# A change to a kernel

A Trainium2 kernel in Tile for eight cores. Each change is traced through the code before it is run; then its result is given, and at the end why.

## The inputs

From the reference program:

~~~python
D_MODEL = 1024
BATCH = 1
SEQ = 128
DEPTH = 1
DEC_BATCH = 1
DEC_SEQ = 512
PAST_LEN = 128
GRID_W = 64
HEAD_DIM = 64
ATTN_DIM = D_MODEL // 2
N_HEADS = ATTN_DIM // HEAD_DIM
N_KV = 2
KV_GROUP = N_HEADS // N_KV
KV_DIM = N_KV * HEAD_DIM
CONV_DIM = D_MODEL - ATTN_DIM
CONV_WIDTH = 3
D_FF = -(-(8 * D_MODEL) // (3 * 256)) * 256
IN_DIM = ATTN_DIM + 2 * KV_DIM + 3 * CONV_DIM
ROT_PAIRS = HEAD_DIM // 4
ROPE_THETA = 10000.0
Q_BLOCK = 128
RMS_EPS = 1e-6
kernel_name = "hymba_diffusion_prefix_step"
_drawn_inputs = setup_float32
def setup_float32(seed: int = 0) -> dict:
    key = jax.random.key(0)
    ks = jax.random.split(key, 20)
    f = jnp.float32
    nrm = lambda k, shape, s: jax.random.normal(k, shape, f) * s
    return {
        "x_prompt": nrm(ks[0], (BATCH, SEQ, D_MODEL), 1.0),
        "x_sample": nrm(ks[1], (DEC_BATCH, DEC_SEQ, D_MODEL), 1.0),
        "c": nrm(ks[2], (DEC_BATCH, D_MODEL), 1.0),
        "cache_k": nrm(ks[3], (DEC_BATCH, DEPTH, PAST_LEN, N_KV, HEAD_DIM), 1.0),
        "cache_v": nrm(ks[4], (DEC_BATCH, DEPTH, PAST_LEN, N_KV, HEAD_DIM), 1.0),
        "c_ctx": nrm(ks[5], (D_MODEL,), 1.0),
        "norm_mix": 1.0 + nrm(ks[6], (DEPTH, D_MODEL), 0.02),
        "norm_ffn": 1.0 + nrm(ks[7], (DEPTH, D_MODEL), 0.02),
        "w_ada": nrm(ks[8], (DEPTH, D_MODEL, 6 * D_MODEL), 0.5 * D_MODEL ** -0.5),
        "b_ada": nrm(ks[9], (DEPTH, 6 * D_MODEL), 0.02),
        "w_in": nrm(ks[10], (DEPTH, D_MODEL, IN_DIM), D_MODEL ** -0.5),
        "q_norm": 1.0 + nrm(ks[11], (DEPTH, HEAD_DIM), 0.02),
        "k_norm": 1.0 + nrm(ks[12], (DEPTH, HEAD_DIM), 0.02),
        "conv_w": nrm(ks[13], (DEPTH, CONV_WIDTH, CONV_DIM), CONV_WIDTH ** -0.5),
        "attn_out_norm": 1.0 + nrm(ks[14], (DEPTH, ATTN_DIM), 0.02),
        "conv_out_norm": 1.0 + nrm(ks[15], (DEPTH, CONV_DIM), 0.02),
        "w_out": nrm(ks[16], (DEPTH, D_MODEL, D_MODEL), D_MODEL ** -0.5),
        "w_gate_up": nrm(ks[17], (DEPTH, D_MODEL, 2 * D_FF), D_MODEL ** -0.5),
        "w_down": nrm(ks[18], (DEPTH, D_FF, D_MODEL), D_FF ** -0.5),
    }
def setup_float32(seed=0):
    import zlib
    import numpy as np
    out = dict(_drawn_inputs(seed))
    spreads = {}
    factors = {'norm_mix': 2.856,
     'norm_ffn': 8.0,
     'q_norm': 8.0,
     'k_norm': 3.159,
     'attn_out_norm': 8.0,
     'conv_out_norm': 8.0}
    for name, (base, spread) in spreads.items():
        noise = np.random.default_rng([zlib.crc32(name.encode()), seed]).standard_normal(out[name].shape)
        drawn = base * np.exp(spread * noise) if base else spread * noise
        out[name] = __import__('jax').numpy.asarray(drawn.astype(out[name].dtype))
    for name, factor in factors.items():
        out[name] = (out[name] * factor).astype(out[name].dtype)
    return out
def setup_inputs():
    return {k: jnp.asarray(v).astype(jnp.bfloat16) for k, v in setup_float32(0).items()}
~~~

## The kernel

This version passes the check below. Parts that the changes do not touch are left out, as marked.

~~~python
import numpy as np
import ml_dtypes
import concourse.bass as bass
from concourse import mybir
BF = mybir.dt.bfloat16
F32 = mybir.dt.float32
AF = mybir.ActivationFunctionType
OP = mybir.AluOpType
AX = mybir.AxisListType
EPS = 1e-6
R8 = ("core_a", "core_b", "hbm")
def input_shard_spec():
    return {
        "c": (None, R8),
        "c_ctx": (R8,),
        "w_ada": (None, R8, None),
        "w_down": (None, R8, None),
        "conv_w": (None, None, R8),
        "cache_k": (None, None, None, "core_a", None),
        "cache_v": (None, None, None, "core_a", None),
    }
def _rope():
# ... lines 23 to 28 left out
    C = np.stack([c, c], axis=2).reshape(4, 128, 64).transpose(1, 0, 2)
    S = np.stack([-s, s], axis=2).reshape(4, 128, 64).transpose(1, 0, 2)
    return np.ascontiguousarray(np.stack([C, S], axis=1)).reshape(128, 512).astype(np.float32)
ID, BD, ON, SEL = 0, 128, 256, 384
NCONST = SEL + 64
# ... lines 34 to 43 left out
FT = [(0, 128), (128, 128), (256, 96)]
GRP = [(0, 0, 16), (1, 16, 32), (1, 48, 32)]
def kernel(tc, ins, outs):
    nc = tc.nc
    V, A, P, T, SY = nc.vector, nc.scalar, nc.gpsimd, nc.tensor, nc.sync
    d_const = nc.inline_tensor(_consts(), name="cst")
    d_rope = nc.inline_tensor(_rope(), name="ropet")
    with tc.sbuf_pool(name="sb", bufs=1) as sb, tc.psum_pool(name="ps", bufs=1) as pp:
        def t_(shape, name, dt=BF, tag=None):
            return sb.tile(shape, dt, name=name, tag=tag or name)
        def ps(shape, bank, dt=F32):
            return pp.tile(shape, dt, name=f"ps{bank}", tag=f"b{bank}")
        m1a = t_([128, 8, 32], "m1a", F32)
        m2a = t_([128, 8, 64], "m2a", F32)
        mg = [t_([128, 8, w], f"mg{i}") for i, (_, _, w) in enumerate(GRP)]
        h2r = [t_([128, 8, 8, w], f"h2r{i}") for i, (_, _, w) in enumerate(GRP)]
        rv = [t_([128, w // 16, 1024], f"rv{i}") for i, (_, _, w) in enumerate(GRP)]
        gall = t_([96, 8, 1024], "gall")
        shared = [m1a, m2a, *mg, *h2r, *rv, gall]
        with tc.collective(replica_groups=[list(range(8))], shared_outs=[s[:] for s in shared],
                           sems=16) as cc, tc.manual_schedule():
            sems = list(cc.sems)
            def send(dst, src, **kw):
                s = sems.pop(0)
                n = cc.remote_dma_broadcast_einops(dst, src, remote_sem=s, **kw)
                return lambda: cc.wait_inc(s, n, acquire=[dst])
            ct = t_([128, 2], "ct")
            cst = t_([128, NCONST], "cstt")
            vec = t_([56, 128], "vec")
            vec2 = t_([19, 128], "vec2")
            with nc.allow_non_contiguous_dma(reason="tiny column loads"):
                A.dma_start(out=ct[:, 0:1], in_=ins["c_ctx"][:].unsqueeze(1))
                A.dma_start(out=ct[:, 1:2], in_=ins["c"][0, :].unsqueeze(1))
            wa = t_([128, 2048], "wa", tag="sh1")
            x = t_([128, 5, 1024], "x")
            SY.dma_start(out=wa[:], in_=ins["w_ada"][0, :, 0:2048])
            A.dma_start(out=cst[:], in_=d_const[:])
            SY.dma_start(out=vec[0:48, :], in_=ins["b_ada"][0].rearrange("(a b) -> a b", b=128))
            SY.dma_start(out=vec[48:56, :], in_=ins["norm_mix"][0].rearrange("(a b) -> a b", b=128))
            A.preload_act_table_set("natural_log_exp_and_others")
            SY.dma_start(out=x[:, 0, :], in_=ins["x_prompt"][0])
            SY.dma_start(out=x[:, 1:3, :], in_=ins["x_sample"][0, 0:256].rearrange("(j p) n -> p j n", p=128))
            pid = SY.partition_id()
            grp = pid // 4
            win = ins["w_in"][0].rearrange("(k p) n -> p k n", p=128)
            wqkv = t_([128, 8, 3, 64], "wqkv")
            wkvo = t_([128, 8, 2, 64], "wkvo")
            wc = t_([128, 8, 3, 64], "wc")
            rtab = t_([128, 2, 4, 64], "rtab", F32)
            gk = t_([128, 2, 64], "gk")
            ck = t_([128, 64], "ck")
            vaug = t_([128, 6, 128], "vaug")
            xo = t_([80, 1024], "xo")
            wa2 = t_([128, 4096], "wa2")
            wo = t_([128, 8, 1024], "wo")
            wgu = t_([128, 8, 2, 352], "wgu")
            wg_d = ins["w_gate_up"][0].rearrange("(k p) n -> p k n", p=128)
            wd = t_([128, 3, 1024], "wd")
            kTa = t_([64, 6, 128], "kTa")
            qTa = t_([64, 5, 128], "qTa")
            def loads_0():
                SY.dma_start(out=x[:, 3:5, :], in_=ins["x_sample"][0, 256:512].rearrange("(j p) n -> p j n", p=128))
                SY.dma_start(out=wqkv[:, :, 0, :], in_=win[:, :, bass.ds(pid * 64, 64)])
                SY.dma_start(out=wqkv[:, :, 1, :], in_=win[:, :, bass.ds(grp * 64 + 512, 64)])
                SY.dma_start(out=wqkv[:, :, 2, :], in_=win[:, :, bass.ds(grp * 64 + 640, 64)])
            def loads_1():
                for t in range(3):
                    SY.dma_start(out=wc[:, :, t, :], in_=win[:, :, bass.ds(pid * 64 + (768 + 512 * t), 64)])
                SY.dma_start(out=rtab[:], in_=d_rope[:].rearrange("a (b c d) -> a b c d", b=2, c=4))
                SY.dma_start(out=gk[:, 0, :], in_=ins["q_norm"][0].partition_broadcast(128))
                SY.dma_start(out=gk[:, 1, :], in_=ins["k_norm"][0].partition_broadcast(128))
                SY.dma_start(out=vec2[0:8, :], in_=ins["norm_ffn"][0].rearrange("(a b) -> a b", b=128))
                SY.dma_start(out=vec2[8:16, 0:64], in_=ins["attn_out_norm"][0].rearrange("(a b) -> a b", b=64))
                SY.dma_start(out=vec2[8:16, 64:128], in_=ins["conv_out_norm"][0].rearrange("(a b) -> a b", b=64))
                SY.dma_start(out=vec2[16:19, 0:64], in_=ins["conv_w"][0])
                SY.dma_start(out=vec2[16:19, 64:128], in_=ins["conv_w"][0])
                SY.dma_start(out=ck[:], in_=ins["cache_k"][0, 0, :, 0, :])
                SY.dma_start(out=vaug[:, 4, 0:64], in_=ins["cache_v"][0, 0, :, 0, :])
                for q in range(2):
                    SY.dma_start(out=wa2[:, q * 2048:2048 + q * 2048], in_=ins["w_ada"][0, :, 2048 + q * 2048:4096 + q * 2048])
                SY.dma_start(out=wkvo[:, :, 0, :], in_=win[:, :, bass.ds(grp * -64 + 576, 64)])
                SY.dma_start(out=wkvo[:, :, 1, :], in_=win[:, :, bass.ds(grp * -64 + 704, 64)])
                SY.dma_start(out=xo[0:16, :], in_=ins["x_prompt"][0, bass.ds(pid * 16, 16), :])
                for h in range(2):
                    SY.dma_start(out=xo[16 + 32 * h:48 + 32 * h, :], in_=ins["x_sample"][0, bass.ds(pid * 32 + 256 * h, 32), :])
                SY.dma_start(out=wo[0:64], in_=ins["w_out"][0, 0:512, :].rearrange("(r p) n -> p r n", p=64))
                SY.dma_start(out=wo[64:128], in_=ins["w_out"][0, 512:1024, :].rearrange("(r p) n -> p r n", p=64))
            def loads_2():
                for t in range(2):
                    SY.dma_start(out=wgu[:, :, t, :], in_=wg_d[:, :, bass.ds(pid * 352 + 2816 * t, 352)])
            def loads_3():
                for f, (o, n) in enumerate(FT):
                    SY.dma_start(out=wd[0:n, f, :], in_=ins["w_down"][0, o:o + n, :])
# ... lines 137 to 141 left out
            ident = cst[:, ID:ID + 128]
            def keep_warm(n, bank):
                pt = ps([128, 512], bank)
                for _ in range(n):
                    T.matmul(pt[:], warm[:, 0:128], warm[:], start=True, stop=True)
            def rsqrt(out, src, tmp, scale=1.0):
                A.activation(tmp, src, AF.Ln, scale=scale, bias=eps[0:src.shape[0], :])
                A.activation(out, tmp, AF.Exp, scale=-0.5)
# ... lines 150 to 162 left out
            def ada_bias():
# ... lines 164 to 167 left out
                for o in (8, 32):
                    V.tensor_scalar(b8[:, o:o + 8], b8[:, o:o + 8], 0.125, None, OP.add)
            def ada_send(c0, n, recv, name, w, bank, gate=None):
                pt = ps([128, n, 4], bank)
                for j in range(n):
                    T.matmul(pt[:, j, :], w[:, j * 128:(j + 1) * 128], cs[:].rearrange("p a b -> p (a b)"), start=True, stop=True)
                if c0 == 0:
                    ada_bias()
                part = t_([128, n, 2], name + "p", F32)
                V.tensor_tensor(part[:], pt[:, :, 0:2], b8[:, c0:c0 + n].unsqueeze(2).to_broadcast([128, n, 2]), OP.add)
                V.tensor_tensor(part[:], pt[:, :, 2:4], part[:], OP.add)
                if gate is not None:
                    V.tensor_copy(gate, part[0:1, 0, 0:1])
                return send(recv[:], part[:].rearrange("p a b -> p (a b)"), repeat="R p c -> S p R c")
            def ada_recv(wait, n, recv, name):
                wait()
                m = t_([128, n, 2], name, F32)
                V.tensor_reduce(m[:].rearrange("p a b -> p (a b)"), recv[:].rearrange("p r c -> p c r"), AX.X, OP.add)
                return m
            w1 = ada_send(0, 16, m1a, "m1", wa, 6, gate=wc[0:1, 0, 0, 0:1])
            loads_0()
            loads_1()
            ssx = t_([128, 5], "ssx", F32)
            rx = t_([128, 2, 5], "rx", F32)
            dg = t_([128, 5, 128], "dg")
            jk = [t_([128, 1024], f"jk{i}", tag=("tcs", "tss")[i]) for i in range(2)]
            def xnorm(js):
                for j in js:
                    if j in (0, 1, 3):
                        A.activation(jk[0][:], x[:, j, :], AF.Square, accum_out=ssx[:, j:j + 1])
                    else:
                        V.scalar_tensor_tensor(jk[1][:], x[:, j, :], 1.0, x[:, j, :], OP.mult, OP.mult, accum_out=ssx[:, j:j + 1])
                s = slice(js[0], js[-1] + 1)
                rsqrt(rx[:, 0, s], ssx[:, s], rx[:, 1, s], scale=1.0 / 1024)
                for j in js:
                    V.tensor_scalar(dg[:, j, :], ident, rx[:, 0, j:j + 1], None, OP.mult)
            keep_warm(4, 0)
            xnorm([0])
            xnorm([1, 2])
            xnorm([3, 4])
            keep_warm(5, 0)
            m1 = ada_recv(w1, 16, m1a, "m1")
            sh1 = m1[:, 0:8, :]
            a1 = t_([128, 8, 2], "a1", F32)
            V.tensor_tensor(a1[:], m1[:, 8:16, :], nm.unsqueeze(2).to_broadcast([128, 8, 2]), OP.mult)
            def modulate(i, out, src, k, c):
                if i % 2:
                    A.activation(out, src, AF.Identity, bias=sh1[:, k, c:c + 1], scale=a1[:, k, c:c + 1])
                else:
                    V.tensor_scalar(out, src, a1[:, k, c:c + 1], sh1[:, k, c:c + 1], OP.mult, OP.add)
            hP = t_([128, 8, 128], "hP")
            hS = t_([128, 8, 512], "hS")
            for q in range(2):
                pt = ps([128, 4, 128], 6 + q)
                for k in range(4):
                    kk = q * 4 + k
                    T.matmul(pt[:, k, :], x[:, 0, kk * 128:(kk + 1) * 128], dg[:, 0, :], start=True, stop=True)
                for k in range(4):
                    modulate(k, hP[:, q * 4 + k, :], pt[:, k, :], q * 4 + k, 0)
            pP = ps([128, 448], 0)
            pcA = ps([128, 512], 3)
            pU = ps([128, 320], 4)
# ... lines 230 to 232 left out
            gks = t_([128, 2, 64], "gks", F32)
            def half(ap, h):
                r = ap.rearrange("p t (a h i) -> p t a h i", a=2, h=2)
                return r[:, :, :, h, :]
            for h in range(2):
                P.tensor_copy(half(gks[:], h), half(gkf[:], 1 - h))
            CT = t_([128, 4, 2, 64], "CT", F32)
            ST = t_([128, 4, 2, 64], "ST", F32)
            for t in range(2):
                P.tensor_tensor(CT[:, :, t, :], rtab[:, 0], gkf[:, t, :].unsqueeze(1).to_broadcast([128, 4, 64]), OP.mult)
                P.tensor_tensor(ST[:, :, t, :], rtab[:, 1], gks[:, t, :].unsqueeze(1).to_broadcast([128, 4, 64]), OP.mult)
            pq = pp.tile([128, 4, 256], F32, name="pq", tag="b12")
            catT = [t_([128, 8, w], f"catT{i}") for i, (_, _, w) in enumerate(GRP)]
            def conv_z(n, gc, u, name):
                gcs = t_([128, n], name + "g", F32)
                A.copy(gcs[64:128, :], gc)
                z = t_([128, n + 2], name + "z", F32)
                V.memset(z[64:128, 0:1], 0.0)
                V.memset(z[64:128, n + 1:n + 2], 0.0)
                q = n // 2
                for h in range(2):
                    V.tensor_tensor(z[64:128, 1 + q * h:1 + q * h + q], gcs[64:128, q * h:q * h + q], u[64 * h:64 * h + 64, :], OP.mult)
                y = t_([128, n], name + "y", F32)
                A.activation(y[64:128, :], z[64:128, 1:n + 1], AF.Copy, scale=vT2[64:128, 17:18])
                return z, y
            def conv_y(z, y, o, n, gb, dst):
                ys = y[64:128, o:o + n]
                V.scalar_tensor_tensor(ys, z[64:128, o:o + n], vT2[64:128, 16:17], ys, OP.mult, OP.add)
                V.scalar_tensor_tensor(ys, z[64:128, o + 2:o + n + 2], vT2[64:128, 18:19], ys, OP.mult, OP.add)
                V.tensor_tensor(dst[64:128], ys.rearrange("p (s u) -> p s u", s=8), gb.rearrange("p (s u) -> p s u", s=8), OP.mult)
            hts = []
            def trans(k):
                pt = ps([128, 512], 6 + k % 2)
                for j in range(4):
                    T.matmul(pt[:, j * 128:(j + 1) * 128], x[:, j + 1, k * 128:(k + 1) * 128], dg[:, j + 1, :], start=True, stop=True)
                modulate(k, hS[:, k, :], pt[:], k, 1)
            trans(0)
            for k in range(8):
                if k < 7:
                    trans(k + 1)
                if k == 6:
                    w2 = ada_send(16, 32, m2a, "m2", wa2, 5)
                w3 = wqkv[:, k].rearrange("p a b -> p (a b)")
# ... lines 276 to 304 left out
            pkt = ps([64, 6, 128], 6, BF)
            pqt = ps([64, 5, 128], 7, BF)
            T.transpose(pkt[:, 4, :], ck[:], ident)
            A.activation(sqs[:, :, 1, :], pqv[:, :, 1, :], AF.Square)
            V.tensor_reduce(ss[:, 1, :], sqs[:, :, 1, :], AX.X, OP.add)
            A.activation(sqs[:, :, 0, :], pqv[:, :, 0, :], AF.Square)
            rsqrt(rr[:, 0, 1], ss[:, 1], rr[:, 1, 1], scale=1.0 / 64)
            sqp = t_([128, 3, 64], "sqp", F32)
            ssp = t_([128, 3], "ssp", F32)
            rrp = t_([128, 2, 3], "rrp", F32)
            A.activation(sqp[:, 0:2, :].rearrange("p a b -> p (a b)"), pP[:, 0:128], AF.Square)
            def rope(a, sl):
                n = sl.stop - sl.start
                V.tensor_tensor(tcs[:, a, sl], pqv[:, sl, a, :], CT[:, sl, a, :], OP.mult)
                for h in range(2):
                    V.tensor_tensor(half(tss[:, a, sl], h), half(pqv[:, sl, a, :], 1 - h), half(ST[:, sl, a, :], h), OP.mult)
                V.tensor_tensor(tcs[:, a, sl], tcs[:, a, sl], tss[:, a, sl], OP.add)
                V.tensor_tensor(qkr[:, a, sl], tcs[:, a, sl], rr[:, 0, a, sl].unsqueeze(2).to_broadcast([128, n, 64]), OP.mult)
            rope(1, slice(0, 4))
            V.tensor_reduce(ss[:, 0, :], sqs[:, :, 0, :], AX.X, OP.add)
            rsqrt(rr[:, 0, 0], ss[:, 0], rr[:, 1, 0], scale=1.0 / 64)
            V.tensor_reduce(ssp[:, 0:2], sqp[:, 0:2], AX.X, OP.add)
            rsqrt(rrp[:, 0, 0:2], ssp[:, 0:2], rrp[:, 1, 0:2], scale=1.0 / 64)
            qkp = t_([128, 2, 64], "qkp")
            kvo = t_([128, 2, 2, 64], "kvo")
            A.copy(vT2[:], pvt[:])
            V.scalar_tensor_tensor(qkp[:, 1, :], pP[:, 64:128], rrp[:, 0, 1:2], gkf[:, 1, :], OP.mult, OP.mult)
            for j in range(4):
                T.transpose(pkt[:, j, :], qkr[:, 1, j, :], ident)
            T.transpose(pkt[:, 5, :], qkp[:, 1, :], ident)
            A.copy(kTa[:], pkt[:])
            rope(0, slice(0, 2))
            V.scalar_tensor_tensor(qkp[:, 0, :], pP[:, 0:64], rrp[:, 0, 0:1], gkf[:, 0, :], OP.mult, OP.mult)
            for j in range(2):
                T.transpose(pqt[:, j, :], qkr[:, 0, j, :], ident)
            T.transpose(pqt[:, 4, :], qkp[:, 0, :], ident)
            A.copy(qTa[:, 0:2, :], pqt[:, 0:2, :])
            A.copy(qTa[:, 4, :], pqt[:, 4, :])
            rope(0, slice(2, 4))
            for j in range(2, 4):
                T.transpose(pqt[:, j, :], qkr[:, 0, j, :], ident)
            A.copy(qTa[:, 2:4, :], pqt[:, 2:4, :])
            A.copy(vaug[:, 0:4, 0:64], pqv[:, :, 2, :])
            A.copy(vaug[:, 5, 0:64], pP[:, 128:192])
            sc = ps([128, 4, 128], 5)
            s01 = pp.tile([128, 2, 512], F32, name="s01", tag="b12")
            nmj = t_([128, 4, 2], "nmj", F32)
# ... lines 352 to 356 left out
            sj = [s01[:, 0, :], s01[:, 1, :], s2[:], s3[:]]
            def scores(j):
                T.matmul(sj[j], qTa[:, j, :], kTa[:, 0:4, :].rearrange("p a b -> p (a b)"), start=True, stop=True)
                T.matmul(sc[:, j, :], qTa[:, j, :], kTa[:, 4, :], start=True, stop=True, skip_group_check=True)
            def maxes(j):
                V.tensor_reduce(nmj[:, j, 0:1], sj[j], AX.X, OP.max, negate=True)
                V.tensor_reduce(nmj[:, j, 1:2], sc[:, j, :], AX.X, OP.max, negate=True)
                V.tensor_tensor(nmx[:, j:j + 1], nmj[:, j, 0:1], nmj[:, j, 1:2], OP.min)
            def pass2(h, s4, sl):
                q2 = qTa[:, 2 * h:2 * h + 2, :].rearrange("p a b -> p (a b)")
                for i in range(5):
                    T.matmul(s4[i], kTa[:, i, :], q2, start=(i % 2 == 0), stop=False, skip_group_check=True)
                for i in range(5):
                    for j in range(2):
                        jj = 2 * h + j
                        T.matmul(s4[i][:, j * 128:(j + 1) * 128], nmx[:, jj:jj + 1].to_broadcast([128, 128]), ident,
                                 start=False, stop=True, skip_group_check=True)
                for ap, i0, n in sl:
                    A.activation(pTj[:, h, i0:i0 + n, :], ap, AF.Exp)
            def values(h, po):
                for i in range(5):
                    T.matmul(po, vaug[:, i, :], pTj[:, h, i, :], start=(i == 0), stop=(i == 4), skip_group_check=True)
                A.activation(rec[:, h, 0, :], po[64:128], AF.Ln)
                A.activation(rec[:, h, 1, :], rec[:, h, 0, :], AF.Exp, scale=-1.0)
                V.tensor_tensor(catT[1 + h][0:64], po[0:64].rearrange("p (s u) -> p s u", s=8),
                                rec[:, h, 1, :].rearrange("p (s u) -> p s u", s=8), OP.mult)
            kvs = t_([128, 2, 64], "kvs", F32)
            zc, yc = conv_z(512, pcA[64:128, :], pU[:, 0:256], "cs")
            scores(0)
            scores(1)
            A.copy(kvs[:].rearrange("p a b -> p (a b)"), pP[:, 320:448])
            gpb = t_([64, 128], "gpb", F32)
            A.copy(gpb[:], pP[0:64, 192:320])
            zp, yp = conv_z(128, pP[64:128, 192:320], pU[:, 256:320], "cp")
            maxes(0)
            pa = ps([128, 4, 128], 0)
            T.matmul(pa[:, 0, :], qTa[:, 4, :], kTa[:, 5, :], start=True, stop=True)
            scores(2)
            scores(3)
            V.tensor_reduce(nmx[:, 4:5], pa[:, 0, :], AX.X, OP.max, negate=True)
            maxes(1)
            T.matmul(pa[:, 1, :], kTa[:, 5, :], qTa[:, 4, :], start=True, stop=False, skip_group_check=True)
            T.matmul(pa[:, 1, :], nmx[:, 4:5].to_broadcast([128, 128]), ident, start=False, stop=True, skip_group_check=True)
            pTp = t_([128, 128], "pTp")
            A.activation(pTp[:], pa[:, 1, :], AF.Exp)
            st0 = pp.tile([128, 2, 512], F32, name="st0", tag="b12")
            st0b = ps([128, 2, 256], 3)
            hv = st0[:].rearrange("p a (b c) -> p (a b) c", b=2)
            conv_y(zp, yp, 0, 128, gpb[:], catT[0])
            conv_y(zc, yc, 0, 256, pcA[0:64, 0:256], catT[1])
            conv_y(zc, yc, 256, 256, pcA[0:64, 256:512], catT[2])
            T.matmul(pa[:, 2, :], vaug[:, 5, :], pTp[:], start=True, stop=True, skip_group_check=True)
            recp = t_([64, 2, 128], "recp", F32)
            A.activation(recp[:, 0, :], pa[64:128, 2, :], AF.Ln)
            A.activation(recp[:, 1, :], recp[:, 0, :], AF.Exp, scale=-1.0)
            pass2(0, [hv[:, i, :] for i in range(4)] + [st0b[:, 0, :]],
                  [(hv[:, 0:2, :], 0, 2), (hv[:, 2:4, :], 2, 2), (st0b[:, 0, :].unsqueeze(1), 4, 1)])
            V.tensor_tensor(catT[0][0:64], pa[0:64, 2, :].rearrange("p (s u) -> p s u", s=8),
                            recp[:, 1, :].rearrange("p (s u) -> p s u", s=8), OP.mult)
            m2 = ada_recv(w2, 32, m2a, "m2")
            wmg = [None] * 3
            wmg[0] = send(mg[0][:], catT[0][:], rearrange="R p S c -> S p R c")
            maxes(2)
            maxes(3)
            values(0, st0b[:, 1, :])
            wmg[0]()
            wmg[1] = send(mg[1][:], catT[1][:], rearrange="R p S c -> S p R c")
            st1 = [ps([128, 2, 256], b) for b in (6, 7, 4)]
            pass2(1, [st1[i // 2][:, i % 2, :] for i in range(5)],
                  [(st1[0][:], 0, 2), (st1[1][:], 2, 2), (st1[2][:, 0:1, :], 4, 1)])
            P.tensor_copy(wgu[0:1, 0, 0, 0:1], mg[0][0:1, 0, 0:1])
            loads_2()
            A.activation(sqp[:, 2, :], kvs[:, 0, :], AF.Square)
            V.tensor_reduce(ssp[:, 2:3], sqp[:, 2, :], AX.X, OP.add)
            rsqrt(rrp[:, 0, 2:3], ssp[:, 2:3], rrp[:, 1, 2:3], scale=1.0 / 64)
# ... lines 432 to 434 left out
            V.tensor_copy(kvo[:, 1, 0, :], vaug[:, 5, 0:64])
            for t in range(2):
                SY.dma_start(out=outs[2 + t][0, 0], in_=kvo[:, t])
            a2 = t_([128, 8, 2], "a2", F32)
            V.tensor_tensor(a2[:], m2[:, 16:24, :], nf.unsqueeze(2).to_broadcast([128, 8, 2]), OP.mult)
            g2b = t_([128, 8, 2], "g2b")
            V.tensor_copy(g2b[:], m2[:, 24:32, :])
            xT = t_([128, 8, 80], "xT")
            pt = ps([128, 8, 80], 5, BF)
            for k in range(8):
                T.transpose(pt[:, k, :], xo[:, k * 128:(k + 1) * 128], cst[0:80, ID:ID + 80])
            V.tensor_copy(xT[:], pt[:])
            values(1, st1[2][:, 1, :])
            wmg[1]()
            wmg[2] = send(mg[2][:], catT[2][:], rearrange="R p S c -> S p R c")
            wmg[2]()
            P.tensor_copy(wd[0:1, 0, 0:1], mg[1][0:1, 0, 0:1])
            loads_3()
            G2 = t_([128, 2, 1024], "G2", F32)
            xmb = t_([128, 8, 80], "xmb")
            dbank = [0, 3, 4]
            def dense(i, out):
                c, o, w = GRP[i]
                m = mg[i]
                pd = ps([128, 10, w], dbank[i])
                msq = t_([128, 8, w], f"msq{i}")
                A.activation(msq[:], m[:], AF.Square)
                mgg = t_([128, 8, w], f"mgg{i}")
                V.tensor_tensor(mgg[:], m[:], vT2[:, 8:16].unsqueeze(2).to_broadcast([128, 8, w]), OP.mult)
                for r in range(8):
                    T.matmul(pd[:, 8, :], cst[:, BD:BD + 128], msq[:, r, :], start=(r == 0), stop=(r == 7), skip_group_check=True)
                rr = t_([128, 4, w], f"rrd{i}", F32)
                rsqrt(rr[:, 0, :], pd[:, 8, :], rr[:, 1, :])
                mgs = t_([128, 8, w], f"mgs{i}")
                V.tensor_tensor(mgs[:], mgg[:], rr[:, 0, :].unsqueeze(1).to_broadcast([128, 8, w]), OP.mult)
                yield
                xm = t_([128, 8, w], f"xm{i}", F32)
                xsq = t_([128, 8, w], f"xsq{i}")
                xa = t_([128, 8, w], f"xa{i}", F32)
                for n2 in range(2):
                    sl = slice(n2 * 4, n2 * 4 + 4)
                    for n in range(4):
                        nn = n2 * 4 + n
                        for r in range(8):
                            T.matmul(pd[:, nn, :], wo[:, r, nn * 128:(nn + 1) * 128], mgs[:, r, :], start=(r == 0), stop=(r == 7), skip_group_check=True)
                    yield
                for n2 in range(2):
                    sl = slice(n2 * 4, n2 * 4 + 4)
                    V.tensor_tensor(xm[:, sl, :], pd[:, sl, :], m2[:, sl, c:c + 1].to_broadcast([128, 4, w]), OP.mult)
                    V.tensor_tensor(xm[:, sl, :], xm[:, sl, :], xT[:, sl, o:o + w], OP.add)
                    A.activation(xsq[:, sl, :], xm[:, sl, :], AF.Square)
                    V.tensor_tensor(xa[:, sl, :], xm[:, sl, :], a2[:, sl, c:c + 1].to_broadcast([128, 4, w]), OP.mult)
                yield
                for nn in range(8):
                    T.matmul(pd[:, 9, :], cst[:, ON:ON + 128], xsq[:, nn, :], start=(nn == 0), stop=(nn == 7), skip_group_check=True)
                rsqrt(rr[:, 2, :], pd[:, 9, :], rr[:, 3, :])
                V.tensor_tensor(xa[:], xa[:], rr[:, 2, :].unsqueeze(1).to_broadcast([128, 8, w]), OP.mult)
                h2 = t_([128, 8, w], f"h2{i}")
                V.tensor_tensor(h2[:], xa[:], m2[:, 8:16, c:c + 1].to_broadcast([128, 8, w]), OP.add)
                A.copy(xmb[:, :, o:o + w], xm[:])
                out.append(send(h2r[i][:], h2[:], repeat="R p k t -> S p R k t"))
                yield
            act = [t_([128, 3, w // 16, 8, 16], f"act{i}") for i, (_, _, w) in enumerate(GRP)]
            gu = {}
            def gate_up(i, f, pg, pu):
                _, _, w = GRP[i]
                fo, fm = FT[f]
                for (pt, t) in ((pg, 0), (pu, 1)):
                    for k in range(8):
                        T.matmul(pt[0:fm, :], wgu[:, k, t, fo:fo + fm], h2r[i][:, :, k, :], start=(k == 0), stop=(k == 7), skip_group_check=True)
            def glu(i, f, pg, pu):
# ... lines 506 to 508 left out
                sg = sb.tile([128, 8 * w], F32, name="sg", tag=f"sg{i}", bufs=2)
# ... lines 510 to 539 left out
            def store(i, wait):
                wait()
                if i == 0:
                    SY.dma_start(out=outs[0][0].rearrange("(r u) n -> u r n", u=16), in_=gall[0:16])
                else:
                    SY.dma_start(out=outs[1][0].rearrange("(h r v) n -> h v r n", h=2, r=8)[i - 1], in_=gall[32 * i:32 * i + 32])
            def g2rows(ci):
                pt = pp.tile([128, 2, 512], F32, name="pg2", tag="b12")
                for n in range(2):
                    for j in range(4):
                        T.matmul(pt[:, n, j * 128:(j + 1) * 128], g2b[:, n * 4 + j, ci:ci + 1].to_broadcast([128, 128]), ident, start=True, stop=True)
                A.copy(G2[:, ci, :], pt[:].rearrange("p a b -> p (a b)"))
            wh = []
            dP, d0, d1 = dense(0, wh), dense(1, wh), dense(2, wh)
            def step(d, n=1):
                for _ in range(n):
                    next(d)
# ... lines 557 to 561 left out
            step(d1, 1)
            step(d0, 1)
            step(d1, 2)
            step(d0, 1)
            step(d1, 1)
            wh[0]()
            gpp = pp.tile([128, 2, 512], F32, name="gpp", tag="b12")
            gate_up(0, 0, gpp[:, 0, 0:128], gpp[:, 1, 0:128])
            step(d1, 1)
# ... lines 571 to 595 left out
            pf = pp.tile([128, 2, 512], F32, name="pf", tag="b12")
# ... lines 597 to 620 left out
~~~

## The check

Each version is built for the chip and then run in the instruction-level simulator with its race detector on. The run must end, and the outputs must be finite and agree with the reference within bounds. A version can fail by a data race, a semaphore race, a deadlock, NaN or inf, wrong values, a read of memory that it has not written, or a refusal by the build. The simulator fills memory that was never written with NaN and refuses most reads of bytes that still belong to an earlier tile. Tile gives a tile its slot at its first write; tiles of one tag take their slots in the order in which the code first writes them, while other ready work may be reordered; a deadlock over slots is found when the kernel is built. The race detector takes semaphore waits and drains, with what follows from them, as order. Queue order serves between TensorE's matmuls and transposes, except in the row-tile case below; on another engine it does not order a compute instruction's write after an earlier compute instruction's read, whatever the distance. It also counts as data races, when nothing orders them, two engines on one PSUM bank and 32-partition quadrant, reads included; two matmuls from different row tiles of one tiling mode into one bank and quadrant; and two Pool instructions in which different Q7 cores both read or both write the same 16 partitions, the cores being counted from each operand's start partition. A wait on an engine's compute instruction covers its earlier compute instructions. Most reads of SBUF or PSUM bytes last written under another tensor's name are refused, padding included.

## Change 1, to the kernel above

~~~diff
--- before.py
+++ after.py
@@ -11,6 +11,7 @@
 R8 = ("core_a", "core_b", "hbm")
 def input_shard_spec():
     return {
+        "x_prompt": (None, R8, None),
         "c": (None, R8),
         "c_ctx": (R8,),
         "w_ada": (None, R8, None),
@@ -59,9 +60,10 @@
         h2r = [t_([128, 8, 8, w], f"h2r{i}") for i, (_, _, w) in enumerate(GRP)]
         rv = [t_([128, w // 16, 1024], f"rv{i}") for i, (_, _, w) in enumerate(GRP)]
         gall = t_([96, 8, 1024], "gall")
-        shared = [m1a, m2a, *mg, *h2r, *rv, gall]
+        hX = [t_([128, 8, 4, 80], f"hX{i}") for i in range(2)]
+        shared = [m1a, m2a, *hX, *mg, *h2r, *rv, gall]
         with tc.collective(replica_groups=[list(range(8))], shared_outs=[s[:] for s in shared],
-                           sems=16) as cc, tc.manual_schedule():
+                           sems=18) as cc, tc.manual_schedule():
             sems = list(cc.sems)
             def send(dst, src, **kw):
                 s = sems.pop(0)
@@ -75,16 +77,17 @@
                 A.dma_start(out=ct[:, 0:1], in_=ins["c_ctx"][:].unsqueeze(1))
                 A.dma_start(out=ct[:, 1:2], in_=ins["c"][0, :].unsqueeze(1))
             wa = t_([128, 2048], "wa", tag="sh1")
-            x = t_([128, 5, 1024], "x")
+            xo = t_([80, 1024], "xo")
             SY.dma_start(out=wa[:], in_=ins["w_ada"][0, :, 0:2048])
             A.dma_start(out=cst[:], in_=d_const[:])
             SY.dma_start(out=vec[0:48, :], in_=ins["b_ada"][0].rearrange("(a b) -> a b", b=128))
             SY.dma_start(out=vec[48:56, :], in_=ins["norm_mix"][0].rearrange("(a b) -> a b", b=128))
             A.preload_act_table_set("natural_log_exp_and_others")
-            SY.dma_start(out=x[:, 0, :], in_=ins["x_prompt"][0])
-            SY.dma_start(out=x[:, 1:3, :], in_=ins["x_sample"][0, 0:256].rearrange("(j p) n -> p j n", p=128))
+            SY.dma_start(out=xo[0:16, :], in_=ins["x_prompt"][0])
             pid = SY.partition_id()
             grp = pid // 4
+            for h in range(2):
+                SY.dma_start(out=xo[16 + 32 * h:48 + 32 * h, :], in_=ins["x_sample"][0, bass.ds(pid * 32 + 256 * h, 32), :])
             win = ins["w_in"][0].rearrange("(k p) n -> p k n", p=128)
             wqkv = t_([128, 8, 3, 64], "wqkv")
             wkvo = t_([128, 8, 2, 64], "wkvo")
@@ -93,7 +96,6 @@
             gk = t_([128, 2, 64], "gk")
             ck = t_([128, 64], "ck")
             vaug = t_([128, 6, 128], "vaug")
-            xo = t_([80, 1024], "xo")
             wa2 = t_([128, 4096], "wa2")
             wo = t_([128, 8, 1024], "wo")
             wgu = t_([128, 8, 2, 352], "wgu")
@@ -102,13 +104,12 @@
             kTa = t_([64, 6, 128], "kTa")
             qTa = t_([64, 5, 128], "qTa")
             def loads_0():
-                SY.dma_start(out=x[:, 3:5, :], in_=ins["x_sample"][0, 256:512].rearrange("(j p) n -> p j n", p=128))
                 SY.dma_start(out=wqkv[:, :, 0, :], in_=win[:, :, bass.ds(pid * 64, 64)])
                 SY.dma_start(out=wqkv[:, :, 1, :], in_=win[:, :, bass.ds(grp * 64 + 512, 64)])
                 SY.dma_start(out=wqkv[:, :, 2, :], in_=win[:, :, bass.ds(grp * 64 + 640, 64)])
-            def loads_1():
                 for t in range(3):
                     SY.dma_start(out=wc[:, :, t, :], in_=win[:, :, bass.ds(pid * 64 + (768 + 512 * t), 64)])
+            def loads_1():
                 SY.dma_start(out=rtab[:], in_=d_rope[:].rearrange("a (b c d) -> a b c d", b=2, c=4))
                 SY.dma_start(out=gk[:, 0, :], in_=ins["q_norm"][0].partition_broadcast(128))
                 SY.dma_start(out=gk[:, 1, :], in_=ins["k_norm"][0].partition_broadcast(128))
@@ -123,9 +124,6 @@
                     SY.dma_start(out=wa2[:, q * 2048:2048 + q * 2048], in_=ins["w_ada"][0, :, 2048 + q * 2048:4096 + q * 2048])
                 SY.dma_start(out=wkvo[:, :, 0, :], in_=win[:, :, bass.ds(grp * -64 + 576, 64)])
                 SY.dma_start(out=wkvo[:, :, 1, :], in_=win[:, :, bass.ds(grp * -64 + 704, 64)])
-                SY.dma_start(out=xo[0:16, :], in_=ins["x_prompt"][0, bass.ds(pid * 16, 16), :])
-                for h in range(2):
-                    SY.dma_start(out=xo[16 + 32 * h:48 + 32 * h, :], in_=ins["x_sample"][0, bass.ds(pid * 32 + 256 * h, 32), :])
                 SY.dma_start(out=wo[0:64], in_=ins["w_out"][0, 0:512, :].rearrange("(r p) n -> p r n", p=64))
                 SY.dma_start(out=wo[64:128], in_=ins["w_out"][0, 512:1024, :].rearrange("(r p) n -> p r n", p=64))
             def loads_2():
@@ -184,46 +182,59 @@
                 m = t_([128, n, 2], name, F32)
                 V.tensor_reduce(m[:].rearrange("p a b -> p (a b)"), recv[:].rearrange("p r c -> p c r"), AX.X, OP.add)
                 return m
-            w1 = ada_send(0, 16, m1a, "m1", wa, 6, gate=wc[0:1, 0, 0, 0:1])
             loads_0()
-            loads_1()
-            ssx = t_([128, 5], "ssx", F32)
-            rx = t_([128, 2, 5], "rx", F32)
-            dg = t_([128, 5, 128], "dg")
-            jk = [t_([128, 1024], f"jk{i}", tag=("tcs", "tss")[i]) for i in range(2)]
-            def xnorm(js):
-                for j in js:
-                    if j in (0, 1, 3):
-                        A.activation(jk[0][:], x[:, j, :], AF.Square, accum_out=ssx[:, j:j + 1])
-                    else:
-                        V.scalar_tensor_tensor(jk[1][:], x[:, j, :], 1.0, x[:, j, :], OP.mult, OP.mult, accum_out=ssx[:, j:j + 1])
-                s = slice(js[0], js[-1] + 1)
-                rsqrt(rx[:, 0, s], ssx[:, s], rx[:, 1, s], scale=1.0 / 1024)
-                for j in js:
-                    V.tensor_scalar(dg[:, j, :], ident, rx[:, 0, j:j + 1], None, OP.mult)
-            keep_warm(4, 0)
-            xnorm([0])
-            xnorm([1, 2])
-            xnorm([3, 4])
-            keep_warm(5, 0)
+            w1 = ada_send(0, 16, m1a, "m1", wa, 6)
+            ssx = t_([80, 1], "ssx", F32)
+            rx = t_([80, 2], "rx", F32)
+            dgf = t_([80, 80], "dgf", F32)
+            dg = t_([80, 2, 80], "dg")
+            jk = t_([80, 1024], "jk", tag="tcs")
+            A.activation(jk[:], xo[:], AF.Square, accum_out=ssx[:])
+            rsqrt(rx[:, 0:1], ssx[:], rx[:, 1:2], scale=1.0 / 1024)
+            V.tensor_scalar(dgf[:], cst[0:80, ID:ID + 80], rx[:, 0:1], None, OP.mult)
+            V.tensor_copy(dg[:, 0, :], dgf[:])
+            V.tensor_tensor(dg[:, 1, :], dgf[:], dg[:, 0, :], OP.subtract)
+            xtp = [ps([128, 4, 80], 6 + q) for q in range(2)]
+            for k in range(8):
+                for t in range(2):
+                    T.matmul(xtp[k // 4][:, k % 4, :], xo[:, k * 128:(k + 1) * 128], dg[:, t, :], start=(t == 0), stop=(t == 1))
+            xT = t_([128, 8, 80], "xT")
+            pt = ps([128, 8, 80], 5, BF)
+            for k in range(8):
+                T.transpose(pt[:, k, :], xo[:, k * 128:(k + 1) * 128], cst[0:80, ID:ID + 80])
+            keep_warm(12, 0)
             m1 = ada_recv(w1, 16, m1a, "m1")
             sh1 = m1[:, 0:8, :]
             a1 = t_([128, 8, 2], "a1", F32)
             V.tensor_tensor(a1[:], m1[:, 8:16, :], nm.unsqueeze(2).to_broadcast([128, 8, 2]), OP.mult)
-            def modulate(i, out, src, k, c):
-                if i % 2:
-                    A.activation(out, src, AF.Identity, bias=sh1[:, k, c:c + 1], scale=a1[:, k, c:c + 1])
-                else:
-                    V.tensor_scalar(out, src, a1[:, k, c:c + 1], sh1[:, k, c:c + 1], OP.mult, OP.add)
+            hown = t_([128, 8, 80], "hown")
+            wx = []
+            for q in range(2):
+                for kk in range(4):
+                    k = 4 * q + kk
+                    for c, sl in ((1, slice(16, 80)), (0, slice(0, 16))):
+                        if (k + c) % 2:
+                            A.activation(hown[:, k, sl], xtp[q][:, kk, sl], AF.Identity, bias=sh1[:, k, c:c + 1], scale=a1[:, k, c:c + 1])
+                        else:
+                            V.tensor_scalar(hown[:, k, sl], xtp[q][:, kk, sl], a1[:, k, c:c + 1], sh1[:, k, c:c + 1], OP.mult, OP.add)
+                wx.append(send(hX[q][:], hown[:, 4 * q:4 * q + 4, :], repeat="R p k t -> S p R k t"))
+            V.tensor_copy(rtab[0:1, 0, 0, 0:1], hown[0:1, 7, 0:1])
+            loads_1()
+            loads_2()
+            loads_3()
+            V.tensor_copy(xT[:], pt[:])
             hP = t_([128, 8, 128], "hP")
             hS = t_([128, 8, 512], "hS")
+            keep_warm(8, 0)
+            def relayout(k):
+                q, kk = k // 4, k % 4
+                A.copy(hP[:, k, :].rearrange("p (r u) -> p r u", r=8), hX[q][:, :, kk, 0:16])
+                V.tensor_copy(hS[:, k, :].rearrange("p (g r u) -> p r g u", g=2, r=8),
+                              hX[q][:, :, kk, 16:80].rearrange("p r (g u) -> p r g u", g=2))
             for q in range(2):
-                pt = ps([128, 4, 128], 6 + q)
-                for k in range(4):
-                    kk = q * 4 + k
-                    T.matmul(pt[:, k, :], x[:, 0, kk * 128:(kk + 1) * 128], dg[:, 0, :], start=True, stop=True)
-                for k in range(4):
-                    modulate(k, hP[:, q * 4 + k, :], pt[:, k, :], q * 4 + k, 0)
+                wx[q]()
+                for kk in range(4):
+                    relayout(4 * q + kk)
             pP = ps([128, 448], 0)
             pcA = ps([128, 512], 3)
             pU = ps([128, 320], 4)
@@ -243,9 +254,7 @@
                 P.tensor_tensor(ST[:, :, t, :], rtab[:, 1], gks[:, t, :].unsqueeze(1).to_broadcast([128, 4, 64]), OP.mult)
             pq = pp.tile([128, 4, 256], F32, name="pq", tag="b12")
             catT = [t_([128, 8, w], f"catT{i}") for i, (_, _, w) in enumerate(GRP)]
-            def conv_z(n, gc, u, name):
-                gcs = t_([128, n], name + "g", F32)
-                A.copy(gcs[64:128, :], gc)
+            def conv_z(n, gcs, u, name):
                 z = t_([128, n + 2], name + "z", F32)
                 V.memset(z[64:128, 0:1], 0.0)
                 V.memset(z[64:128, n + 1:n + 2], 0.0)
@@ -260,16 +269,7 @@
                 V.scalar_tensor_tensor(ys, z[64:128, o:o + n], vT2[64:128, 16:17], ys, OP.mult, OP.add)
                 V.scalar_tensor_tensor(ys, z[64:128, o + 2:o + n + 2], vT2[64:128, 18:19], ys, OP.mult, OP.add)
                 V.tensor_tensor(dst[64:128], ys.rearrange("p (s u) -> p s u", s=8), gb.rearrange("p (s u) -> p s u", s=8), OP.mult)
-            hts = []
-            def trans(k):
-                pt = ps([128, 512], 6 + k % 2)
-                for j in range(4):
-                    T.matmul(pt[:, j * 128:(j + 1) * 128], x[:, j + 1, k * 128:(k + 1) * 128], dg[:, j + 1, :], start=True, stop=True)
-                modulate(k, hS[:, k, :], pt[:], k, 1)
-            trans(0)
             for k in range(8):
-                if k < 7:
-                    trans(k + 1)
                 if k == 6:
                     w2 = ada_send(16, 32, m2a, "m2", wa2, 5)
                 w3 = wqkv[:, k].rearrange("p a b -> p (a b)")
@@ -305,47 +305,48 @@
             pkt = ps([64, 6, 128], 6, BF)
             pqt = ps([64, 5, 128], 7, BF)
             T.transpose(pkt[:, 4, :], ck[:], ident)
-            A.activation(sqs[:, :, 1, :], pqv[:, :, 1, :], AF.Square)
-            V.tensor_reduce(ss[:, 1, :], sqs[:, :, 1, :], AX.X, OP.add)
-            A.activation(sqs[:, :, 0, :], pqv[:, :, 0, :], AF.Square)
-            rsqrt(rr[:, 0, 1], ss[:, 1], rr[:, 1, 1], scale=1.0 / 64)
             sqp = t_([128, 3, 64], "sqp", F32)
             ssp = t_([128, 3], "ssp", F32)
             rrp = t_([128, 2, 3], "rrp", F32)
-            A.activation(sqp[:, 0:2, :].rearrange("p a b -> p (a b)"), pP[:, 0:128], AF.Square)
-            def rope(a, sl):
-                n = sl.stop - sl.start
+            qkp = t_([128, 2, 64], "qkp")
+            kvo = t_([128, 2, 2, 64], "kvo")
+            def rope1(a, sl):
                 V.tensor_tensor(tcs[:, a, sl], pqv[:, sl, a, :], CT[:, sl, a, :], OP.mult)
                 for h in range(2):
                     V.tensor_tensor(half(tss[:, a, sl], h), half(pqv[:, sl, a, :], 1 - h), half(ST[:, sl, a, :], h), OP.mult)
                 V.tensor_tensor(tcs[:, a, sl], tcs[:, a, sl], tss[:, a, sl], OP.add)
+            def rope2(a, sl):
+                n = sl.stop - sl.start
                 V.tensor_tensor(qkr[:, a, sl], tcs[:, a, sl], rr[:, 0, a, sl].unsqueeze(2).to_broadcast([128, n, 64]), OP.mult)
-            rope(1, slice(0, 4))
+            lo, hi = slice(0, 2), slice(2, 4)
+            A.copy(vT2[:], pvt[:])
+            A.activation(sqs[:, :, 1, :], pqv[:, :, 1, :], AF.Square)
+            V.tensor_tensor(tcs[:, 1], pqv[:, :, 1, :], CT[:, :, 1, :], OP.mult)
+            V.tensor_reduce(ss[:, 1, :], sqs[:, :, 1, :], AX.X, OP.add)
+            A.activation(sqs[:, :, 0, :], pqv[:, :, 0, :], AF.Square)
+            rsqrt(rr[:, 0, 1], ss[:, 1], rr[:, 1, 1], scale=1.0 / 64)
+            for h in range(2):
+                V.tensor_tensor(half(tss[:, 1], h), half(pqv[:, :, 1, :], 1 - h), half(ST[:, :, 1, :], h), OP.mult)
+            V.tensor_tensor(tcs[:, 1], tcs[:, 1], tss[:, 1], OP.add)
+            rope2(1, slice(0, 4))
+            for j in range(4):
+                T.transpose(pkt[:, j, :], qkr[:, 1, j, :], ident)
             V.tensor_reduce(ss[:, 0, :], sqs[:, :, 0, :], AX.X, OP.add)
             rsqrt(rr[:, 0, 0], ss[:, 0], rr[:, 1, 0], scale=1.0 / 64)
+            rope1(0, lo)
+            rope2(0, lo)
+            for j in range(2):
+                T.transpose(pqt[:, j, :], qkr[:, 0, j, :], ident)
+            A.copy(kTa[:, 0:5, :], pkt[:, 0:5, :])
+            A.copy(qTa[:, 0:2, :], pqt[:, 0:2, :])
+            A.activation(sqp[:, 0:2, :].rearrange("p a b -> p (a b)"), pP[:, 0:128], AF.Square)
+            rope1(0, hi)
+            rope2(0, hi)
             V.tensor_reduce(ssp[:, 0:2], sqp[:, 0:2], AX.X, OP.add)
             rsqrt(rrp[:, 0, 0:2], ssp[:, 0:2], rrp[:, 1, 0:2], scale=1.0 / 64)
-            qkp = t_([128, 2, 64], "qkp")
-            kvo = t_([128, 2, 2, 64], "kvo")
-            A.copy(vT2[:], pvt[:])
-            V.scalar_tensor_tensor(qkp[:, 1, :], pP[:, 64:128], rrp[:, 0, 1:2], gkf[:, 1, :], OP.mult, OP.mult)
-            for j in range(4):
-                T.transpose(pkt[:, j, :], qkr[:, 1, j, :], ident)
-            T.transpose(pkt[:, 5, :], qkp[:, 1, :], ident)
-            A.copy(kTa[:], pkt[:])
-            rope(0, slice(0, 2))
-            V.scalar_tensor_tensor(qkp[:, 0, :], pP[:, 0:64], rrp[:, 0, 0:1], gkf[:, 0, :], OP.mult, OP.mult)
-            for j in range(2):
-                T.transpose(pqt[:, j, :], qkr[:, 0, j, :], ident)
-            T.transpose(pqt[:, 4, :], qkp[:, 0, :], ident)
-            A.copy(qTa[:, 0:2, :], pqt[:, 0:2, :])
-            A.copy(qTa[:, 4, :], pqt[:, 4, :])
-            rope(0, slice(2, 4))
-            for j in range(2, 4):
-                T.transpose(pqt[:, j, :], qkr[:, 0, j, :], ident)
-            A.copy(qTa[:, 2:4, :], pqt[:, 2:4, :])
             A.copy(vaug[:, 0:4, 0:64], pqv[:, :, 2, :])
-            A.copy(vaug[:, 5, 0:64], pP[:, 128:192])
+            gcs = t_([128, 512], "csg", F32)
+            A.copy(gcs[64:128, :], pcA[64:128, :])
             sc = ps([128, 4, 128], 5)
             s01 = pp.tile([128, 2, 512], F32, name="s01", tag="b12")
             nmj = t_([128, 4, 2], "nmj", F32)
@@ -381,51 +382,68 @@
                 V.tensor_tensor(catT[1 + h][0:64], po[0:64].rearrange("p (s u) -> p s u", s=8),
                                 rec[:, h, 1, :].rearrange("p (s u) -> p s u", s=8), OP.mult)
             kvs = t_([128, 2, 64], "kvs", F32)
-            zc, yc = conv_z(512, pcA[64:128, :], pU[:, 0:256], "cs")
             scores(0)
             scores(1)
+            for j in range(2, 4):
+                T.transpose(pqt[:, j, :], qkr[:, 0, j, :], ident)
+            for t in (1, 0):
+                V.scalar_tensor_tensor(qkp[:, t, :], pP[:, t * 64:t * 64 + 64], rrp[:, 0, t:t + 1], gkf[:, t, :], OP.mult, OP.mult)
+            T.transpose(pkt[:, 5, :], qkp[:, 1, :], ident)
+            T.transpose(pqt[:, 4, :], qkp[:, 0, :], ident)
+            A.copy(qTa[:, 2:5, :], pqt[:, 2:5, :])
+            A.copy(kTa[:, 5, :], pkt[:, 5, :])
+            maxes(0)
+            maxes(1)
+            gps = t_([128, 128], "gps", F32)
+            gpb = t_([64, 128], "gpb", F32)
+            zc, yc = conv_z(512, gcs, pU[:, 0:256], "cs")
+            A.copy(vaug[:, 5, 0:64], pP[:, 128:192])
             A.copy(kvs[:].rearrange("p a b -> p (a b)"), pP[:, 320:448])
-            gpb = t_([64, 128], "gpb", F32)
             A.copy(gpb[:], pP[0:64, 192:320])
-            zp, yp = conv_z(128, pP[64:128, 192:320], pU[:, 256:320], "cp")
-            maxes(0)
+            A.copy(gps[64:128, :], pP[64:128, 192:320])
+            zp, yp = conv_z(128, gps, pU[:, 256:320], "cp")
+            scores(2)
+            scores(3)
             pa = ps([128, 4, 128], 0)
             T.matmul(pa[:, 0, :], qTa[:, 4, :], kTa[:, 5, :], start=True, stop=True)
-            scores(2)
-            scores(3)
+            st0 = pp.tile([128, 2, 512], F32, name="st0", tag="b12")
+            st0b = ps([128, 2, 256], 4)
+            hv = st0[:].rearrange("p a (b c) -> p (a b) c", b=2)
+            pass2(0, [hv[:, i, :] for i in range(4)] + [st0b[:, 0, :]],
+                  [(hv[:, 0:2, :], 0, 2), (hv[:, 2:4, :], 2, 2), (st0b[:, 0, :].unsqueeze(1), 4, 1)])
             V.tensor_reduce(nmx[:, 4:5], pa[:, 0, :], AX.X, OP.max, negate=True)
-            maxes(1)
             T.matmul(pa[:, 1, :], kTa[:, 5, :], qTa[:, 4, :], start=True, stop=False, skip_group_check=True)
             T.matmul(pa[:, 1, :], nmx[:, 4:5].to_broadcast([128, 128]), ident, start=False, stop=True, skip_group_check=True)
             pTp = t_([128, 128], "pTp")
             A.activation(pTp[:], pa[:, 1, :], AF.Exp)
-            st0 = pp.tile([128, 2, 512], F32, name="st0", tag="b12")
-            st0b = ps([128, 2, 256], 3)
-            hv = st0[:].rearrange("p a (b c) -> p (a b) c", b=2)
             conv_y(zp, yp, 0, 128, gpb[:], catT[0])
-            conv_y(zc, yc, 0, 256, pcA[0:64, 0:256], catT[1])
-            conv_y(zc, yc, 256, 256, pcA[0:64, 256:512], catT[2])
             T.matmul(pa[:, 2, :], vaug[:, 5, :], pTp[:], start=True, stop=True, skip_group_check=True)
             recp = t_([64, 2, 128], "recp", F32)
             A.activation(recp[:, 0, :], pa[64:128, 2, :], AF.Ln)
             A.activation(recp[:, 1, :], recp[:, 0, :], AF.Exp, scale=-1.0)
-            pass2(0, [hv[:, i, :] for i in range(4)] + [st0b[:, 0, :]],
-                  [(hv[:, 0:2, :], 0, 2), (hv[:, 2:4, :], 2, 2), (st0b[:, 0, :].unsqueeze(1), 4, 1)])
+            maxes(2)
             V.tensor_tensor(catT[0][0:64], pa[0:64, 2, :].rearrange("p (s u) -> p s u", s=8),
                             recp[:, 1, :].rearrange("p (s u) -> p s u", s=8), OP.mult)
             m2 = ada_recv(w2, 32, m2a, "m2")
             wmg = [None] * 3
             wmg[0] = send(mg[0][:], catT[0][:], rearrange="R p S c -> S p R c")
-            maxes(2)
             maxes(3)
+            conv_y(zc, yc, 0, 256, pcA[0:64, 0:256], catT[1])
             values(0, st0b[:, 1, :])
             wmg[0]()
             wmg[1] = send(mg[1][:], catT[1][:], rearrange="R p S c -> S p R c")
-            st1 = [ps([128, 2, 256], b) for b in (6, 7, 4)]
+            conv_y(zc, yc, 256, 256, pcA[0:64, 256:512], catT[2])
+            st1 = [ps([128, 2, 256], b) for b in (6, 7, 3)]
             pass2(1, [st1[i // 2][:, i % 2, :] for i in range(5)],
                   [(st1[0][:], 0, 2), (st1[1][:], 2, 2), (st1[2][:, 0:1, :], 4, 1)])
-            P.tensor_copy(wgu[0:1, 0, 0, 0:1], mg[0][0:1, 0, 0:1])
-            loads_2()
+            a2 = t_([128, 8, 2], "a2", F32)
+            V.tensor_tensor(a2[:], m2[:, 16:24, :], nf.unsqueeze(2).to_broadcast([128, 8, 2]), OP.mult)
+            g2b = t_([128, 8, 2], "g2b")
+            V.tensor_copy(g2b[:], m2[:, 24:32, :])
+            values(1, st1[2][:, 1, :])
+            wmg[1]()
+            wmg[2] = send(mg[2][:], catT[2][:], rearrange="R p S c -> S p R c")
+            wmg[2]()
             A.activation(sqp[:, 2, :], kvs[:, 0, :], AF.Square)
             V.tensor_reduce(ssp[:, 2:3], sqp[:, 2, :], AX.X, OP.add)
             rsqrt(rrp[:, 0, 2:3], ssp[:, 2:3], rrp[:, 1, 2:3], scale=1.0 / 64)
@@ -435,24 +453,9 @@
             V.tensor_copy(kvo[:, 1, 0, :], vaug[:, 5, 0:64])
             for t in range(2):
                 SY.dma_start(out=outs[2 + t][0, 0], in_=kvo[:, t])
-            a2 = t_([128, 8, 2], "a2", F32)
-            V.tensor_tensor(a2[:], m2[:, 16:24, :], nf.unsqueeze(2).to_broadcast([128, 8, 2]), OP.mult)
-            g2b = t_([128, 8, 2], "g2b")
-            V.tensor_copy(g2b[:], m2[:, 24:32, :])
-            xT = t_([128, 8, 80], "xT")
-            pt = ps([128, 8, 80], 5, BF)
-            for k in range(8):
-                T.transpose(pt[:, k, :], xo[:, k * 128:(k + 1) * 128], cst[0:80, ID:ID + 80])
-            V.tensor_copy(xT[:], pt[:])
-            values(1, st1[2][:, 1, :])
-            wmg[1]()
-            wmg[2] = send(mg[2][:], catT[2][:], rearrange="R p S c -> S p R c")
-            wmg[2]()
-            P.tensor_copy(wd[0:1, 0, 0:1], mg[1][0:1, 0, 0:1])
-            loads_3()
             G2 = t_([128, 2, 1024], "G2", F32)
             xmb = t_([128, 8, 80], "xmb")
-            dbank = [0, 3, 4]
+            dbank = [0, 4, 3]
             def dense(i, out):
                 c, o, w = GRP[i]
                 m = mg[i]
@@ -562,9 +565,9 @@
             step(d1, 1)
             step(d0, 1)
             step(d1, 2)
+            wh[0]()
             step(d0, 1)
             step(d1, 1)
-            wh[0]()
             gpp = pp.tile([128, 2, 512], F32, name="gpp", tag="b12")
             gate_up(0, 0, gpp[:, 0, 0:128], gpp[:, 1, 0:128])
             step(d1, 1)
~~~

### Trace

1. The diff, hunk by hunk.
 - `input_shard_spec`: `x_prompt` is split by `R8` on its row axis.
 - Shared tiles: `hX0`, `hX1` of [128, 8, 4, 80] bf16; `sems` 16 to 18.
 - Loads: `x` goes; `xo` [80, 1024] is loaded first; `wc` moves into `loads_0`.
 - Front: the norm runs on 80 own rows (`ssx`, `rx`, `dgf`, `dg`, `jk` in tag `tcs`), `xtp` in banks 6 and 7, `pt` in bank 5, `hown`, two broadcasts, a gate on `rtab`, all loads early, `relayout` into `hP` and `hS`.
 - `conv_z` takes a ready `gcs`; `trans` goes.
 - Rope, transposes and copies are reordered; `kTa` and `qTa` are copied in other pieces.
 - Attention: `st0b` moves from bank 3 to 4, the third `st1` from 4 to 3; maxima, convolution and sends are reordered.
 - Tail: `dbank` [0, 4, 3]; `wh[0]()` two steps earlier.

2. Are the rows of `xo` the right ones? 128 rows over 8 give 16 local rows, so `ins["x_prompt"][0]` is [16, 1024] and fits `xo[0:16]`. Shard order must equal `pid`: `w_down` is split by the same `R8` against `wgu` columns at `pid * 352`, and `conv_w` against `wc` at `pid * 64`; both fix it. Sample rows are `pid*32 + 256*h`, h = 0 into partitions 16..47, h = 1 into 48..79. The highest is 7*32 + 256 + 31 = 511, in bounds.

3. Norm. `jk[:]` is [80, 1024] bf16, 2048 B, in the slot later used by `tcs`; its only access is the Square, so the slot frees. `rsqrt` takes `eps[0:80]`, and `ssx` is written by `accum_out`. `dgf` is fp32, `dg[:, 0]` its bf16 rounding, `dg[:, 1]` the remainder: legal VectorE operands, all starting at partition 0.

4. PSUM flags for `xtp`: does the start of one pair harm another? k = 0: t = 0 starts, t = 1 adds and stops. k = 1 starts in the same bank and clears bits, but the Trainium skill's PSUM page says that `first_mm` clears bits and leaves data; pair 0 is complete. k = 3 ends at 4*80*4 = 1280 B, inside one bank; k = 4 moves to bank 7 and k = 7 ends there. Each output is [128, 80] from a [80, 128] stationary operand and [80, 80] moving operand.

5. Bank succession at the front. The first `ada_send` uses bank 6 and is drained by the two adds into `part`, before `xtp[0]` is first written. Bank 5 holds `pt`, read by `V.tensor_copy(xT[:], pt[:])`, issued ahead of the bank 5 tile of `w2` at k = 6. No outer `pt` is assigned between the transposes and that copy; those in `keep_warm` and `ada_send` are local. `ada_bias` is partly left out.

6. Modulation. For k = 0: c = 1 goes to ScalarE for columns 16..79, c = 0 to VectorE for 0..15; k = 1 swaps them; k = 7 is like k = 1. Column 1 of `ct` is `c`, column 0 `c_ctx`, which matches. Do two engines meet in bank 6? Both read one tile, and same-bank accesses of two engines within a tensor are serialised by the framework. All 80 columns of each `hown` row are written before its send.

7. Broadcast. Source `hown[:, 4q:4q+4, :]` is p, k, t = 128, 4, 80; destination p, R, k, t = 128, 8, 4, 80: the form already used for `h2r`. The q = 1 modulation writes k = 4..7 while the first send reads 0..3, so they are disjoint. Two sends more, two semaphores more. Both sends precede both waits on every core, and `w1` is sent before anything waits, so no cross-core circle forms. `wx[q]()` acquires `hX[q]` ahead of its four relayouts.

8. Relayout. `hP[:, k]` as (r, u) = (8, 16) takes `hX[q][:, :, kk, 0:16]`: row 16r+u. `hS` as (g, r, u) viewed p r g u takes 64 columns as (g, u): row 256g+32r+u, which equals the load formula. k = 0, 3, 4, 7 map to q, kk = (0,0), (0,3), (1,0), (1,3). All 128 and 512 columns of each chunk are written.

9. Early loads. The gate writes one fp32 of `rtab`, then the table DMA overwrites it, ordered as a write after write. `wgu` and `wd` have their own tags and are first written here; the removed Pool gates delayed DMAs and supplied no data. `wc` loses its gate in the same way. SBUF grows by two `hX` (10240 B), `hown` 1280 and `dgf` 320, against `x` 10240 and `dg` 960, about 0.6 KiB.

10. Rope. `rr[:, 0, 1]` is made before `rope2(1, ...)`, `rr[:, 0, 0]` before `rope2(0, lo)`. `pkt[:, 0:5]` is complete (slot 4 from `ck`) before `A.copy(kTa[:, 0:5, :], ...)`. `scores(0)` and `scores(1)` read `qTa` 0..1 and `kTa` 0..4, all copied. Slots 2..4 of `qTa` and slot 5 of `kTa` are copied before `scores(2)` and the `pa` product, and `rrp[:, 0, 0:2]` exists before `qkp`. Every read of `pq` (squares, rope halves, `vaug`) precedes the `b12` tile `s01`. The copy of `vT2` precedes `sc`.

11. Bank 0: the reads of `pP` are the square, two `qkp` products, `vaug`, `kvs`, `gpb`, `gps`; all stand before the first write of `pa`. `gps[64:128]` and `gcs[64:128]` are written before `conv_z` reads them.

12. Does the bank 3 and 4 exchange make a circle? `st0b` in bank 4 needs `pU` free: its last read is in `conv_z` for "cp", ahead of `pass2(0)` and independent of it. `st0` needs `s01` free, which `maxes(1)` gives. `st1[2]` in bank 3 needs `pcA` free: the last read is the second `conv_y(zc, ...)`, issued before `pass2(1)`. The VectorE path to it runs through `maxes(3)` and `values(0)`, which need only TensorE work issued earlier. The banks of `s2` and `s3` are left out; with banks 6 and 7 they follow `pkt` and `pqt`, drained before `scores(2)`, and `maxes(3)` frees them before `st1`. Bank 4 also ends without a circle, since the last read of `pU` does not need `pass2(0)`.

13. `pass2(0)` uses `nmx` 0 and 1, written by `maxes(0)` and `maxes(1)`. In each bank, i even starts and i odd finds cleared bits and overwrites; `st0b` gets i = 4 with a start. `values(0)` then starts in the other half of that bank, after the scores have been completed. `catT[1]` rows 64..127 come from the first `conv_y(zc)` and rows 0..63 from `values(0)`, both before `wmg[1]`; `catT[2]` likewise before `wmg[2]`.

14. Tail. `dense(1)` in bank 4 follows `st0b`, `dense(2)` in bank 3 follows `st1[2]`; 10*32*4 = 1280 B. Could a later tile find the wrong bank held? The five `d1` steps are all printed and end at the `step(d1, 1)` after `gate_up(0, 0, ...)`, so `d1` has read bank 3 for the last time by then; lines 557-561 and 571-595 are left out. `wh[0]()` waits for a send already issued on every core, so its earlier place blocks nothing.

15. Weighing: no printed line gives a race, an unwritten read or a slot circle. The riskiest new access is the read of `hX` by `relayout`, closed by `wx[q]()` with its `acquire` and by the index match of step 8. Next is the bank exchange, closed by the second `conv_y(zc, ...)` standing before `st1`. What remains is the left-out bank use and about 0.6 KiB of SBUF. The forecast is a pass.

Verdict before the run: it passes the check (chance of passing: 85 in 100).

### Result

The version passed the check.

## Why change 1 passed

A near version deadlocked:

~~~text
concourse.bass_interp.DeadlockException: Deadlock detected!
Tile s01_546 (needed by I-554, InstMatmult from kernel.py::359) is waiting for a slot of tag 'b12' of pool 'ps' (bufs=1); all of that tag's slots are held by pq_353.
If the tiles on a line above must be live at the same time, raise bufs= for their tag or give some of them another tag.
Core 0, ins I-555, InstMatmult from kernel.py::360 deadlocked waiting for instruction I-554, InstMatmult from kernel.py::359 to start in instruction I-555
Core 0, ins I-556, InstMatmult from kernel.py::359 deadlocked waiting for instruction I-555, InstMatmult from kernel.py::360 to start in instruction I-556
[cut]
~~~

From that version to this one:

~~~diff
--- before.py
+++ after.py
@@ -345,4 +345,5 @@
             V.tensor_reduce(ssp[:, 0:2], sqp[:, 0:2], AX.X, OP.add)
             rsqrt(rrp[:, 0, 0:2], ssp[:, 0:2], rrp[:, 1, 0:2], scale=1.0 / 64)
+            A.copy(vaug[:, 0:4, 0:64], pqv[:, :, 2, :])
             gcs = t_([128, 512], "csg", F32)
             A.copy(gcs[64:128, :], pcA[64:128, :])
@@ -396,5 +397,4 @@
             gps = t_([128, 128], "gps", F32)
             gpb = t_([64, 128], "gpb", F32)
-            A.copy(vaug[:, 0:4, 0:64], pqv[:, :, 2, :])
             zc, yc = conv_z(512, gcs, pU[:, 0:256], "cs")
             A.copy(vaug[:, 5, 0:64], pP[:, 128:192])
~~~

The place that broke in the near version is the handover of tag `b12`, which has one slot, from `pq` to `s01`. `scores(0)` makes the first write of `s01`, so every read of `pq` has to be able to finish without TensorE work queued behind that write. `A.copy(vaug[:, 0:4, 0:64], pqv[:, :, 2, :])` is the last of these reads in the code. It stands before `sc` and `scores(0)`, so nothing behind the scores holds it back.

The near version put that copy after `A.copy(qTa[:, 2:5, :], pqt[:, 2:5, :])` and `A.copy(kTa[:, 5, :], pkt[:, 5, :])`. Those need the transposes of `pqt` 2 to 4 and `pkt` 5, which follow `scores(0)` and `scores(1)` on TensorE. Its message says that `s01_546`, needed by I-554, waits while `pq_353` holds the slot, and I-555 and I-556 wait in a chain behind I-554. The message is cut off before the ScalarE side; the printed order closes the circle: scores, transposes, the `qTa` copy, the `vaug` copy, then the slot.

The one slot of `b12` and its holder `pq` come from the message; a tile gives its slot back only after its last access; the Trainium skill's PSUM page gives ScalarE's strict FIFO and matmuls in program order. The build found the deadlock, so no program reached a chip.

The trace in hindsight. The forecast was right. Step 10 decided it: "Every read of `pq` (squares, rope halves, `vaug`) precedes the `b12` tile `s01`". It did not trace the ScalarE-to-TensorE circle that the order avoids, and step 15 ranked `hX` as riskiest instead. One detail of step 1 is false, though nothing rests on it: `xo` is not loaded first, since the loads of `ct`, `wa`, `cst` and `vec` stand ahead of it. Recounted: the tiles that step 9 names grow by 10240 + 1280 + 320 - 10240 - 960 = 640 B, and `ssx` and `rx`, which it leaves out, shrink by 16 + 32 = 48 B; the printed `d1` steps are 1 + 2 + 1 + 1 = 5, as many as `dense` has yields. Parts of step 5 (`ada_bias`), step 10 (bank of `pvt`), step 12 (banks of `s2` and `s3`) and step 14 (the `dP` steps before `wh[0]()`) rest on left-out lines. The pass settles the doubts of step 15, left-out bank use and SBUF space, for the build and the simulator.

To carry over. When a change reorders copies and matmuls around a PSUM tag with one slot, check that every reader of the old tile can finish without waiting, through its own engine's queue, on TensorE work queued behind the new tile's first write.
